# A change to a kernel

A Trainium2 kernel in raw Bass. Each change is traced through the code before it is run; then its result is given, and at the end why.

## The inputs

From the reference program:

~~~python
D_MODEL = 1024
BATCH = 1
SEQ = 256
DEPTH = 2
NSA_HEADS = 8
NSA_GROUPS = 2
NSA_HPG = NSA_HEADS // NSA_GROUPS
NSA_DK = 64
NSA_DV = 64
CMP_BLOCK = 32
CMP_STRIDE = 16
SLC_BLOCK = 64
N_SELECT = 16
WINDOW = 512
MLA_HEADS = 8
MLA_NOPE = 64
MLA_ROPE = 32
MLA_V = 64
MLA_Q_RANK = 384
MLA_KV_RANK = 256
ROPE_THETA = 10000.0
D_FF = 2816
N_MOD = 9
Q_BLOCK = 128
NORM_EPS = 1e-6
IN_SPLITS = (
    NSA_HEADS * NSA_DK,
    NSA_GROUPS * NSA_DK,
    NSA_GROUPS * NSA_DV,
    NSA_GROUPS * NSA_DK,
    NSA_GROUPS * NSA_DV,
    NSA_GROUPS * NSA_DK,
    NSA_GROUPS * NSA_DV,
    3 * NSA_HEADS,
    MLA_Q_RANK,
    MLA_KV_RANK,
    MLA_ROPE,
    2 * D_MODEL,
)
IN_TOTAL = sum(IN_SPLITS)
N_MIXERS = 2
N_A_LAYERS = (DEPTH + 1) // 2
N_B_LAYERS = DEPTH // 2
RMS_EPS = 1e-6
LRU_WIDTH = D_MODEL
LRU_HEADS = 4
LRU_BLOCK = LRU_WIDTH // LRU_HEADS
CONV_WIDTH = 4
LRU_C = 8.0
RWKV_HEAD = 64
RWKV_HEADS = D_MODEL // RWKV_HEAD
DECAY_LORA = 64
AAA_LORA = 64
GATE_LORA = 128
def setup_inputs(seed=0):
    out = dict(first_inputs(seed))
    for name, value in second_inputs(seed + 1).items():
        if name != "x":
            out[name + "_2"] = value
    return out
def setup_inputs(seed=0):
    import zlib
    import numpy as np
    out = dict(_drawn_inputs(seed))
    spreads = {}
    factors = {'cmpk_pe': 3.374,
     'mla_q_norm': 8.0,
     'mla_kv_norm': 5.332,
     'a_conv_b_2': 2.81,
     'a_gate_b_2': 8.0,
     'b_w1_2': 8.0,
     'b_w2_2': 8.0,
     'b_a0_2': 2.907,
     'b_a1_2': 2.999,
     'b_a2_2': 3.08,
     'b_gn_b_2': 33.685,
     'a_b_in_2': 3.126,
     'b_gn_g_2': 2.667}
    for name, (base, spread) in spreads.items():
        noise = np.random.default_rng([zlib.crc32(name.encode()), seed]).standard_normal(out[name].shape)
        drawn = base * np.exp(spread * noise) if base else spread * noise
        out[name] = __import__('jax').numpy.asarray(drawn.astype(out[name].dtype))
    for name, factor in factors.items():
        out[name] = (out[name] * factor).astype(out[name].dtype)
    return out
~~~

## The kernel

This version passes the check below. Parts that the changes do not touch are left out, as marked.

~~~python
import numpy as np
import concourse.bass as bass
from concourse import mybir
from contextlib import ExitStack
F32 = mybir.dt.float32
F32R = mybir.dt.float32r
ALU = mybir.AluOpType
ACT = mybir.ActivationFunctionType
AX = mybir.AxisListType
P = 128
D = 1024
S = 256
KD = D // P
QT = S // P
DEPTH = 2
DFF = 2816
KF = DFF // P
NMOD = 9
HEADS = 8
GROUPS = 2
HPG = HEADS // GROUPS
DK = 64
CMP_BLOCK, CMP_STRIDE = 32, 16
NCMP = S // CMP_STRIDE - CMP_BLOCK // CMP_STRIDE + 1
NOPE, ROPE = 64, 32
QH = NOPE + ROPE
# ... lines 27 to 29 left out
EPS = 1e-6
# ... lines 31 to 35 left out
RH, RN = 16, 64
# ... lines 37 to 43 left out
E_HALF = float(np.exp(-0.5))
# ... lines 45 to 51 stand in the diff
AHEAD = SPLITS - 1
def constant_columns():
# ... lines 54 to 58 left out
    half = ROPE // 2
# ... lines 60 to 89 left out
def packed(parts):
    at, n = {}, 0
    for k, w in parts:
        at[k] = (n, n + w)
# ... lines 94 to 97 left out
DELTA = ["before", "upto", "eye", "levels", "within"]
# ... lines 99 to 105 stand in the diff
            ("w0", KD), ("a0", KD), ("k_k", KD), ("k_a", KD), ("r_k", KD), ("gn_g", KD), ("gn_b", KD)]
VEC_AT, VEC_W = packed(VEC_COLS)
def bcast(x, n):
    return x.unsqueeze(len(x.shape)).broadcast_to((*x.shape, n))
# ... lines 110 to 112 left out
class Ledger:
# ... lines 114 to 117 left out
        self.taken = 0
    def sem(self, name):
        if name not in self.sems:
            self.sems[name] = self.ctx.enter_context(self.nc.semaphore(name))
        return self.sems[name]
    def did(self, name, key, also=(), by=1):
        kind = "bank_filled" if name.endswith("_raw") or name in FILLED else name
        self.counts[kind] = self.counts.get(kind, 0) + by
        for event in ((name, key), *also):
            assert event not in self.events, event
            self.events[event] = (kind, self.counts[kind], self.taken)
        return self.sem(kind), by
    def of(self, name, key):
        if self.seen is None:
            return self.sem("first_writing"), 1
        sem, count, taken = self.seen[(name, key)]
        if (name, key) in self.events:
            taken = self.events[(name, key)][2]
        if not self.fixed:
            self.taken = max(self.taken, taken)
        return self.sem(sem), count
def program(nc, dram, out, seen, stream):
    ctx = ExitStack()
    with ctx:
        led = Ledger(nc, ctx, seen)
        did, of = led.did, led.of
        order = []
        kinds, split_no = [], {}
        def ahead(taken):
            last, n, cut = None, max(taken - 1, 0), 0
            while n < len(kinds):
                if n >= taken and (cut == AHEAD or last is not None and n - last >= RING):
                    break
                if last is None and kinds[n] != "ada":
                    last = n
                cut += n >= taken and kinds[n] == "cut"
                n += 1
            return n
        def sb(name, shape, dtype=F32):
            return ctx.enter_context(nc.sbuf_tensor(name, shape, dtype))
# ... lines 158 to 160 left out
        ring = sb("weight_ring", [P, RING, CW])
        w_lo = nc.alloc_sbuf_tensor_at("weight_lower", [P, RING, CW], F32R, offset=ring_at)
        w_hi = sb("weight_upper", [P, SPLITS, CW], F32R)
        X = sb("x_t", [P, KD, S])
# ... lines 165 to 168 left out
        xn_hl = [xn_hi, sb("xn_lower", [P, KD, S], F32R)]
# ... lines 170 to 176 stand in the diff
        nmax = sb("nmax", [P, 2, HPG])
        den = sb("den", [P, 2, HPG])
        stat = sb("stat", [P, 4, QT * RH])
# ... lines 180 to 191 left out
        def parts(name, *starts, n=KD):
# ... lines 193 to 203 left out
        v_mla = tall(QT, HEADS * DK)
# ... lines 205 to 211 left out
        rope_tmp = take(2 * S)
# ... lines 213 to 219 stand in the diff
        qh = hid[:, MERGE:MERGE + HEADS, :]
# ... lines 221 to 275 left out
        def vec(name, i=0, n=1):
            a = VEC_AT[name][0]
            return vecs[:, a + i:a + i + n]
        def mods(l, seg, k, n=1):
# ... lines 280 to 283 left out
        ident, ones = const("ident"), const("ones")
# ... lines 285 to 294 left out
        PV_OF = {u: i for i, pv in enumerate(PV) for u in pv[3]}
        MERGES_FIRST = 4
        def merge_bank(m):
# ... lines 298 to 323 stand in the diff
                    sp.wait_ge(*of("weights_used", n - RING))
                sp.dma_start(ring[:, n % RING, 0:w], dram[name][i][:, 0:w]).then_inc(
                    led.sem(f"weights_in_{n % RING}"), 16)
            sp.wait_ge(*of("x_final", ((DEPTH - 1, 5), KD - 1)))
            sp.dma_start(out, X[:, :, :]).then_inc(*did("out_stored", 0, by=16))
            sp.wait_ge(*of("out_stored", 0))
        @block.tensor
        def _(pe):
            led.taken, led.fixed = 0, True
            readers = {}
            def refill(*banks):
                for b in banks:
                    for event in readers.pop(b, ()):
                        pe.wait_ge(*of(*event))
            def take_chunk(name, i, w, kind):
                order.append((name, i, w))
                kinds.append(kind)
                led.taken = len(order)
                return len(order) - 1
# ... lines 343 to 353 left out
            def arrived(name, i, w=CW):
                n = take_chunk(name, i, w, "whole")
                pe.wait_ge(led.sem(f"weights_in_{n % RING}"), 16 * (n // RING + 1))
                return ring[:, n % RING, 0:w], ("weights_used", n)
            def mm(o, w, r, first, last):
                return nc.tensor.matmul(o, w, r, start=first, stop=last)
            turn = [0]
            def next_bank(n=4):
                turn[0] += 1
# ... lines 363 to 401 stand in the diff
                pe.wait_ge(*of("squares", (n, k)))
# ... lines 403 to 420 left out
            def project(name, i, x, done, readers_of, b=None):
                w, *used = cut(name, i)
                b = next_bank() if b is None else b
                for k in range(KD):
                    mn = mm3(cols(b), w, k, [part[:, k, :] for part in x], k == 0, k == KD - 1)
# ... lines 426 to 433 stand in the diff
                        mn = mm3(cols(b), w, k, [part[:, k, :] for part in x], k == 0, k == KD - 1)
                        if k == KD - 1:
# ... lines 436 to 449 stand in the diff
                        if m % TILES == 0:
                            wc, *used = cut(name, i0 + m // TILES)
                        if f == 0 and hidden is not None:
# ... lines 453 to 458 left out
                        elif ends:
# ... lines 460 to 482 stand in the diff
                done = "in_raw"
                items = [("w_in", l * 29 + i, (done, (l, i)), [("latent", (l, i)), ("squares", (("m", l), i))])
# ... lines 485 to 491 stand in the diff
                        for i in range(a, b):
                            pe.wait_ge(*of("squares", (("m", l), i)))
                            mn = mm(bank[:, 4 + t, c:c + 1], wk[:, i, t * P:(t + 1) * P],
                                    ones[:, 0:1], i == a, i == b - 1)
# ... lines 496 to 501 stand in the diff
                for c in range(4):
                    mn = mm(cols(4, P, c * P), ones, diag[:, c, :], True, True)
                mn.then_inc(*did("rstd", ("m", l)))
                readers[4] = [("rstd_read", ("m", l))]
# ... lines 506 to 511 stand in the diff
                        for t, b in ((0, b0), (1, b1)):
                            mm(cols(b, TOKW - ROPE), xn[:, k, t * P:(t + 1) * P],
# ... lines 514 to 517 left out
                    mn.then_inc(*did("tok_raw", (l, c), also=[used]))
# ... lines 519 to 522 left out
                refill(6, 7)
                if l == 0:
                    pe.wait_ge(*of("w2_in", 0))
# ... lines 526 to 531 stand in the diff
                            for i in range(CMP_STRIDE):
                                mn = mm(bank[0:DK, 6 + g, v * CMP_STRIDE:v * CMP_STRIDE + NCMP],
# ... lines 534 to 536 left out
                        mn.then_inc(*did("cmp_raw", (l, v, c), also=[used]))
                readers[6] = [("cmp_hidden", (l, 0))]
# ... lines 539 to 544 stand in the diff
                    for e in range(2):
                        h = 2 * p2 + e
                        for k in range(KKV):
                            mn = mm(bank[0:DK, b, e * S:(e + 1) * S],
                                    w[:, k * 512 + h * DK:k * 512 + (h + 1) * DK],
                                    latent_n[:, KQ + k, :], k == 0, k == KKV - 1)
# ... lines 551 to 556 stand in the diff
                    for k in range(KKV):
                        mn = mm(cols(b, 512), latent_n[:, KQ + k, t * P:(t + 1) * P],
                                w[:, k * 512:(k + 1) * 512], k == 0, k == KKV - 1)
                    mn.then_inc(*did("uv_raw", (l, t), also=[used] if t == 1 else []))
# ... lines 561 to 575 left out
                for p2 in range(HEADS // 2):
                    b = next_bank()
                    for e in range(2):
                        for k in range(KQ):
                            if m % TILES == 0:
                                w, used = arrived("w_uq", l * 3 + m // TILES, TILES * QH)
# ... lines 582 to 595 left out
                mm(bank[rr, b, 0:S], const("rot")[rr, :], rope_k[rr, :], True, True).then_inc(
# ... lines 597 to 649 left out
                def unit_values(i):
# ... lines 651 to 660 left out
                    for j in range(HPG):
                        parts = []
# ... lines 663 to 697 left out
                for c in range(4):
                    for name, x, first in (("w_a", oa_hl, 0), ("w_b", ob_hl, 4)):
# ... lines 700 to 703 left out
                        for e in range(2):
                            f = 2 * c + e
                            b = next_bank()
                            for k in range(4):
                                j = e * 4 + k
                                mn = mm3(cols(b), w, j, [part[:, k, :] for part in x], k == 0, k == 3)
                            mn.then_inc(*did(name + "_raw", (l, f), also=used if e else []))
# ... lines 711 to 719 stand in the diff
                ffn(3 * l + 2, l, "ffn2", 3 * l + 2, 3 * l + 3)
# ... lines 721 to 726 left out
            def recurrent(i):
# ... lines 728 to 731 left out
                for g in range(2):
                    for h in range(LRU_HEADS):
                        for e in range(2):
# ... lines 735 to 744 left out
                            mn.then_inc(*did("lru_gate_raw", (g, f), also=used if f % 4 == 3 else []))
# ... lines 746 to 749 left out
            def mem_keys(i):
                for f in range(KD):
                    w, used = arrived("c_w_kv", i * KD + f)
# ... lines 753 to 757 left out
                    mn.then_inc(*did("mem_k_raw", (i, f), also=[used]))
                    readers[b] = [("mem_k", (i, f))]
                    held["mem_k_raw", (i, f)] = b
            def mem_values(i):
                for e in range(2):
                    bs = [2 * e, 2 * e + 1]
                    refill(*bs)
                    for k in range(KD):
                        if k % 2 == 0:
                            w, used = arrived("c_w_v", (i * 2 + e) * KD // 2 + k // 2)
# ... lines 768 to 770 left out
                        if k == KD - 1:
                            mn.then_inc(*did("mem_v_raw", (i, e), also=[used]))
                        elif k % 2:
                            mn.then_inc(*did("chunk_used", (i, "v", e, k), also=[used]))
# ... lines 775 to 847 left out
            def delta_mixer(i):
# ... lines 849 to 852 left out
                for j, wd in ((3, RN), (4, RN), (5, P)):
                    w, used = arrived("lora1", j - 3, KD * wd)
# ... lines 855 to 862 left out
                    w, used = arrived("lora2", j - 3)
# ... lines 864 to 882 left out
            def delta_core():
# ... lines 884 to 892 left out
                for n in range(4):
                    q, b = n // 2, 4 * (1 - n % 2)
                    refill(*range(b, b + 4))
                    for j in range(4):
                        k = 4 * (n % 2) + j
                        for m, src in enumerate((bt, kt_)):
                            for e in range(2):
                                ts = slice(q * P + e * CH, q * P + (e + 1) * CH)
                                for p in range(2):
                                    at = j % 2 * S + m * P
# ... lines 903 to 907 left out
                def in_pairs(b, lhs, rhs, q, done, w=CH):
                    n = 512 // w
                    half = RH // 2
# ... lines 911 to 1012 left out
                def through(c, lhs, rhs, b, done):
# ... lines 1014 to 1019 left out
                    mn.then_inc(*did(done, c))
# ... lines 1021 to 1038 left out
            for i in range(DEPTH):
# ... lines 1040 to 1050 left out
                if i + 1 < DEPTH:
                    squares_of_two((i + 1, 0))
        @block.vector
# ... lines 1054 to 1060 stand in the diff
                    worked[0] = n + 1
                    if kinds[n] == "cut":
                        j = split_no[n]
                        dve.wait_ge(*of("weight_upper", j))
                        V.tensor_tensor(w_lo[:, n % RING, :], ring[:, n % RING, :],
                                        w_hi[:, j % SPLITS, :].bitcast(F32), ALU.subtract).then_inc(
# ... lines 1067 to 1102 stand in the diff
                    last = V.tensor_scalar(root[:, 0, t:t + 1], bank[:, 4 + t, 0:1], 1.0 / cnt, EPS,
                                           ALU.mult, ALU.add)
                    last.then_inc(*did("mean", (n, t), also=[("mean_square", n)] if t else []))
# ... lines 1106 to 1110 left out
                                    ALU.mult).then_inc(*did("diag", (n, t), also=[("rstd_diag", n)] if t else []))
# ... lines 1112 to 1117 stand in the diff
                            *did(event, (n, k), also=[("rstd_read", n)] if k == KD - 1 else []))
                    if k >= LAG and event == "scaled":
                        lower(xn_hl, k - LAG, xn[:, k - LAG, :], ("normed_upper", (n, k - LAG)),
                              ("normed_lower", (n, k - LAG)))
            def squares_add(n, k):
# ... lines 1123 to 1126 left out
                V.tensor_tensor(src[:, 0, :], src[:, 0, :], src[:, k, :], ALU.add).then_inc(
                    *did("squares_added", (n, k)))
            def residual(s, gain, n):
                for f in range(KD):
                    dve.wait_ge(*due("down_raw", (s, f)))
                    b = held["down_raw", (s, f)]
                    V.scalar_tensor_tensor(X[:, f, :], cols(b), gain(f), X[:, f, :], ALU.mult,
                                           ALU.add).then_inc(*did("residual", (s, f)))
                    if f >= 2:
                        squares_add(n, f - 1)
            def ffn(s, l, which, norm):
# ... lines 1138 to 1147 left out
            def mix(l, s, norm):
# ... lines 1149 to 1151 left out
                for v in range(2):
                    dve.wait_ge(*due("kv", (l, v)))
                    x = kv_t[:, v, :].rearrange("p (n i) -> p i n", i=CMP_STRIDE)
                    for c in range(2):
                        a = c * CMP_STRIDE
                        pe_ = vec("pe", (l * 2 + v) * CMP_BLOCK + a, CMP_STRIDE)
                        V.tensor_tensor(blocks_pe[:, v, a:a + CMP_STRIDE, :], x[:, :, c:c + NCMP],
                                        bcast(pe_, NCMP), ALU.add).then_inc(
# ... lines 1160 to 1162 left out
                for t in range(QT):
                    for c, cnt in enumerate((QRANK, KVRANK)):
                        last = V.tensor_scalar(root[:, 0, 2 * c + t:2 * c + t + 1],
                                               bank[:, 4 + t, c:c + 1], 1.0 / cnt, EPS, ALU.mult, ALU.add)
                        last.then_inc(*did("mean", (n, t, c), also=[("mean_square", n)] if t + c == 2 else []))
# ... lines 1168 to 1272 left out
                for c in range(4):
                    for name in ("w_a", "w_b"):
                        for e in range(2):
# ... lines 1276 to 1284 left out
                            else:
# ... lines 1286 to 1288 left out
                                V.tensor_tensor(xn[:, f, :], xn[:, f, :], silu[:, e, :], ALU.add).then_inc(
                                    *did("merged", (s, f)))
                                if f:
                                    lower(xn_hl, f - 1, xn[:, f - 1, :], ("merged_upper", (s, f - 1)),
# ... lines 1293 to 1319 stand in the diff
                dve.wait_ge(*due("rstd", n))
# ... lines 1321 to 1328 left out
            def added(n, gain, event="x_added"):
# ... lines 1330 to 1334 left out
                for k in range(KD):
                    dve.wait_ge(*due("mixed_n", (n, k)))
                    V.tensor_tensor(X[:, k, :], X[:, k, :], t_out[:, k, :], ALU.add).then_inc(
# ... lines 1338 to 1341 left out
            def step(ins, also=()):
# ... lines 1343 to 1420 left out
            def delta_mixer(i):
# ... lines 1422 to 1489 left out
                def used(name, m, out_t, src, op):
# ... lines 1491 to 1517 left out
            def delta_core():
# ... lines 1519 to 1527 left out
                    V.tensor_tensor(of_heads(lak, n), ps[:, 1, 0], mask("before"), ALU.mult).then_inc(
                        *did("mats_part", (n, 0)))
# ... lines 1530 to 1574 left out
                for c in (1, 2):
# ... lines 1576 to 1578 left out
                    at = lambda x: x.rearrange("p (b k) t -> p b k t", b=2)
# ... lines 1580 to 1584 left out
                    V.tensor_tensor(state[:, c + 1], state[:, c + 1], gain_w[:, c], ALU.add).then_inc(
                        *did("state", c + 1))
                    if c == 1:
                        ts = slice(3 * CH, 4 * CH)
                        dve.wait_ge(*due("y_read_raw", 3))
                        V.tensor_tensor(y_read[:, :, ts], chunk_bank(7), ar[:, 1, :, ts], ALU.add).then_inc(
                            *did("y_read", 3))
                for c in range(1, NCH):
# ... lines 1593 to 1598 left out
                    V.tensor_tensor(x, ps, x, ALU.add).then_inc(
# ... lines 1600 to 1634 left out
            work_ahead(len(kinds))
        @block.scalar
# ... lines 1637 to 1643 stand in the diff
                    worked[0] = n + 1
                    if kinds[n] == "cut":
                        j = split_no[n]
                        act.wait_ge(led.sem(f"weights_in_{n % RING}"), 16 * (n // RING + 1))
                        if j >= SPLITS:
                            act.wait_ge(*of("cut_used", j - SPLITS))
                        A.activation(w_hi[:, j % SPLITS, :], ring[:, n % RING, :], ACT.Copy).then_inc(
                            *did("weight_upper", j))
# ... lines 1652 to 1658 stand in the diff
                A.activation(dst[0][:, k, :], src, ACT.Copy).then_inc(*did(*done))
            def squares(n, ready):
                for k in range(KD):
                    if ready is not None:
                        act.wait_ge(*due(*ready(k)))
                    A.activation(sq[:, k, :], X[:, k, :], ACT.Square).then_inc(*did("squares", (n, k)))
            def root_of(n, w=2):
                act.wait_ge(*due("mean_square", n))
                A.activation(root[:, 1, 0:w], root[:, 0, 0:w], ACT.Sqrt).then_inc(*did("root", n))
            def shift(n, sh):
                for k in range(KD):
                    act.wait_ge(*due("scaled", (n, k)))
                    A.activation(xn[:, k, :], xn[:, k, :], ACT.Identity, bias=sh(k)).then_inc(
                        *did("normed", (n, k)))
                    upper(xn_hl, k, xn[:, k, :], ("normed", (n, k)), ("normed_upper", (n, k)))
            def ffn(s):
                for f in range(KF + 1):
                    if f < KF:
# ... lines 1677 to 1679 left out
                        A.activation(silu[:, f % 2, :], cols(held["gate_raw", (s, f)]), ACT.Silu).then_inc(
# ... lines 1681 to 1684 left out
            def mix(l, s):
# ... lines 1686 to 1770 left out
                for f in range(KD):
# ... lines 1772 to 1782 stand in the diff
                    shift(n, lambda k: mods(l, 3 * s3, k))
                    if n == 0:
                        act.dma_start(attn_consts, dram["attn_consts"]).then_inc(
                            *did("attn_consts_in", 0, by=16))
                        act.dma_start(w2[:, :, :], dram["w2"]).then_inc(*did("w2_in", 0, by=16))
# ... lines 1788 to 1793 left out
            def squares2(n, src, ready):
                for k in range(KD):
                    if ready is not None:
                        act.wait_ge(*due(*ready(k)))
                    A.activation(t_sq[:, k, :], src[:, k, :], ACT.Square).then_inc(*did("squares", (n, k)))
            def evac(raw, key, dst, done, func=ACT.Copy, ps=None, **more):
                act.wait_ge(*due(raw, key))
                A.activation(dst, cols(held[raw, key]) if ps is None else ps, func, **more).then_inc(
# ... lines 1802 to 1959 left out
            act.dma_start(slot[10], dram["mem"]).then_inc(*did("mem_in", 0, by=16))
# ... lines 1961 to 1985 left out
            work_ahead(len(kinds))
        @block.gpsimd
        def _(pool):
# ... lines 1989 to 2007 stand in the diff
                    w = 1 if p2 < 0 else 2
                    pool.wait_ge(*of("rot_raw", (l, p2)))
                    x = rope_k[rr, :].rearrange("p (h t) -> p h t", h=1) if p2 < 0 else qh[rr, 2 * p2:2 * p2 + 2, :]
                    G.tensor_tensor(x, x, bcast_mid(const("cos")[rr, :], w), ALU.mult).then_inc(
                        *did("rope_cos", (l, p2)))
                    if p2 == 0:
                        pool.wait_ge(*of("rope_k", l))
                        G.tensor_copy(kh[rr, :, :], bcast_mid(rope_k[rr, :], HEADS)).then_inc(*did("k_mla", l))
                for u in range(NU):
                    kind, g, q = UNITS[u]
                    w = width(kind, q)
# ... lines 2019 to 2025 stand in the diff
                    G.tensor_tensor(kt_, kt_, k_t, ALU.mult).then_inc(*did("k_scaled", 0))
                    for n in range(4):
                        pool.wait_ge(*of("lab", n))
                    for n in range(LEVELS):
                        for q in range(QT):
# ... lines 2031 to 2034 left out
                            G.tensor_tensor(mi[:, q], lab[:, q], bcast_mid(lv, RH), ALU.mult).then_inc(
                                *did("level", (n, q)))
                for q in range(QT):
                    pool.wait_ge(*of("mem_rden", (i, q)))
                    G.tensor_tensor(sc2[:, q], sc2[:, q], bcast(den[:, q, :], S), ALU.mult).then_inc(
                        *did("mem_probs", (i, q)))
    return led.events, order
def tiles(w):
    k, f = w.shape
    t = w.reshape(k // P, P, f // P, P).transpose(2, 0, 1, 3)
    return np.ascontiguousarray(t.reshape(-1, TILES, P, P).transpose(0, 2, 1, 3)).reshape(-1, P, CW)
def columns(v):
    return v.reshape(-1, P).T
def laid_out(x):
# ... lines 2049 to 2055 left out
    d["x"] = a["x"][0].T.reshape(KD, P, S).transpose(1, 0, 2)
    d["consts"] = np.concatenate([CONSTS[k] for k in CONSTS if k not in ATTN + DELTA], 1)
    d["delta_consts"] = np.concatenate([CONSTS[k] for k in DELTA], 1)
# ... lines 2059 to 2065 stand in the diff
             "mem_norm_2", "a_conv_w_2", "a_conv_b_2", "a_b_in_2", "a_gate_b_2", "a_lambda_2",
             "a_b_out_2", "b_mu_2", "b_w0_2", "b_a0_2", "b_k_k_2", "b_k_a_2", "b_r_k_2",
# ... lines 2068 to 2074 stand in the diff
    d["w_in"] = each(lambda l: tiles(np.concatenate(
        [w[l][:, cq], w[l][:, ckv], w[l][:, kc], w[l][:, vc], w[l][:, ks], w[l][:, kw],
# ... lines 2077 to 2108 left out
def build(scrap, nc, shapes):
    seen, stream = None, []
    for target in (*scrap, nc):
        dram = {k: target.dram_tensor(k + "_dram", s, F32, kind="ExternalInput").ap()
# ... lines 2113 to 2125 left out
~~~

## The check

Each version is built for the chip and then run in the instruction-level simulator with its race detector on. The run must end, and the outputs must be finite and agree with the reference within bounds. A version can fail by a data race, a semaphore race, a deadlock, NaN or inf, wrong values, a read of memory that it has not written, or a refusal by the build. The simulator fills memory that was never written with NaN and refuses most reads of bytes that still belong to an earlier tile.

## Change 1, to the kernel above

~~~diff
--- before.py
+++ after.py
@@ -45,7 +45,7 @@
 HEAP = 112 * 256
 TILES = 8
 CW = TILES * P
-RING = 9
+RING = 8
 SPLITS = 4
 FIRST = 3
 LAG = 2
@@ -99,7 +99,7 @@
 CONST_AT, CONST_W = packed([(k, v.shape[1]) for k, v in CONSTS.items() if k not in ATTN + DELTA])
 ATTN_AT, ATTN_W = packed([(k, CONSTS[k].shape[1]) for k in ATTN])
 DELTA_AT, DELTA_W = packed([(k, CONSTS[k].shape[1]) for k in DELTA])
-VEC_COLS = [("b_ada", DEPTH * NMOD * KD), ("c", KD), ("final_norm", KD),
+VEC_COLS = [("b_ada", DEPTH * NMOD * KD), ("final_norm", KD),
             ("mla_q_norm", DEPTH * KQ), ("mla_kv_norm", DEPTH * KKV), ("pe", DEPTH * 2 * CMP_BLOCK),
             ("ln", DEPTH * 6 * KD), ("mem_norm", KD), ("conv_w", CONV * KD), ("conv_b", KD),
             ("b_in", 2 * KD), ("gate_b", 2 * KD), ("lam", KD), ("b_out", KD), ("mu", 6 * KD),
@@ -170,7 +170,7 @@
         consts = sb("consts", [P, CONST_W])
         vecs = sb("vecs", [P, VEC_W])
         mod = sb("mod", [P, DEPTH * NMOD * KD])
-        c_act = sb("c_act", [P, KD])
+        c_rows = sb("c_rows", [P, D])
         silu = sb("silu", [P, 2, S])
         root = sb("root", [P, 4, 4])
         diag = sb("diag", [P, 4, P])
@@ -213,7 +213,6 @@
         rope_k = take(S)
         attn_consts = take(ATTN_W)
         bank = ctx.enter_context(nc.psum_tensor("banks", [P, 8, 512], F32))
-        ada_part = v_mla[:, :, :].rearrange("p a (b c) -> p (a b) c", c=P)
         hid = arena.rearrange("p (k t) -> p k t", t=S)
         hid_hl = parts("hidden", 0, KF * S, n=KF)
         gm = hid[:, 0:MERGE, :]
@@ -298,26 +297,16 @@
             return 4 + m if m < MERGES_FIRST else 7 - PV_OF[m - MERGES_FIRST] % 2
         def width(kind, q):
             return NCMP if kind == "cmp" else (q + 1) * P
-        ADA = [(0, i) for i in range(NMOD * KD)] + [(1, i) for i in range(NMOD * KD)]
-        ADA_PARTS = [(a * KD, b * KD, bk) for a, b, bk in (
-            (0, 2, 6), (2, 3, 7), (3, 8, 6), (8, 9, 7), (9, 12, 6), (12, 18, 7))]
-        ADA_AT = {0: (1, 2), 2: (3, 4), 3: (5,)}
-        FFN_STEPS = KF + KD - 2
-        def ada_chunks(s, step):
-            if s not in ADA_AT:
-                return []
-            a, b = ADA_PARTS[ADA_AT[s][0]][0], ADA_PARTS[ADA_AT[s][-1]][1]
-            at = [min(a + (b - a) * n // FFN_STEPS, b) for n in (step, step + 1)]
-            return [(i, part) for i in range(*at) for part in ADA_AT[s]
-                    if ADA_PARTS[part][0] <= i < ADA_PARTS[part][1]]
+        ADA_AT = {0: (2, 3, 4), 1: (5, 6, 7), 2: (8, 9, 10), 3: (11, 12, 13), 4: (14, 15, 16), 5: (17,)}
+        ADA_STEPS = {0: KF + 4, 1: 23, 2: KF + 4, 3: KF + 4, 4: 23, 5: KF}
+        ADA_FIRST = [seg * KD + k for k in range(KD) for seg in (1, 0)]
         slot_of = {}
-        beside = [i for i in range(2 * NMOD * KD) if i >= ADA_PARTS[0][1] or i % 2]
-        beside_no = {i: n for n, i in enumerate(beside)}
         held = {}
         block = ctx.enter_context(nc.Block())
         @block.sync
         def _(sp):
             led.taken = 0
+            sp.dma_start(c_rows[:, :], dram["c_rows"]).then_inc(*did("c_in", 0, by=16))
             sp.dma_start(vecs[:, :], dram["vecs"]).then_inc(*did("vecs_in", 0, by=16))
             for n, (name, i, w) in enumerate(stream):
                 if n >= RING:
@@ -363,39 +352,14 @@
                 b = (turn[0] - 1) % n
                 refill(b)
                 return b
-            def ada_first():
-                a, b, bk = ADA_PARTS[0]
-                pe.wait_ge(*of("c_act", 0))
-                for i in range(a, b + 1):
-                    if i < b and i not in beside_no:
-                        w, used = arrived("w_ada", i)
-                        for k in range(KD):
-                            mn = mm(bank[:, bk, i - a:i - a + 1], w[:, k * P:(k + 1) * P],
-                                    c_act[:, k:k + 1], k == 0, k == KD - 1)
-                        mn.then_inc(*did("ada_raw", i, also=[used]))
-                    elif i < b:
-                        slot_of[i] = take_chunk("w_ada", i, CW, "ada")
-                    if i == 2:
-                        pe.wait_ge(*of("consts_in", 0))
-                    if i - 3 in beside_no or i == b:
-                        for n in [i - 3] if i < b else [i - 3, i - 1]:
-                            ada_column(n, a, bk)
-                readers[bk] = [("mod_sum", 0)]
-            def ada_column(i, a, bk):
-                pe.wait_ge(*of("ada_part", i))
-                mm(bank[:, bk, i - a:i - a + 1], ada_part[:, beside_no[i] % 8, :], ones[:, 0:1], True, True
-                   ).then_inc(*did("ada_raw", i))
-            def ada_take(s, step):
-                for i, _ in ada_chunks(s, step):
+            def ada_take(chunks):
+                for i in chunks:
                     slot_of[i] = take_chunk("w_ada", i, CW, "ada")
-            def ada_sum(s, step):
-                for i, part in ada_chunks(s, step):
-                    a, b, bk = ADA_PARTS[part]
-                    if i == a:
-                        refill(bk)
-                    ada_column(i, a, bk)
-                    if i == b - 1:
-                        readers[bk] = [("mod_sum", part)]
+            def ada_step(s, step):
+                n = ADA_STEPS.get(s, 0)
+                if step < n:
+                    chunks = [seg * KD + k for seg in ADA_AT[s] for k in range(KD)]
+                    ada_take(chunks[len(chunks) * step // n:len(chunks) * (step + 1) // n])
             def squares_sum(n, k, kn, tts=range(QT)):
                 if k == 0:
                     refill(4, 5)
@@ -426,8 +390,9 @@
                 mn.then_inc(*did(*done, also=used))
                 readers[b] = readers_of
                 held[done] = b
-            def project_first(items, x, ready):
+            def project_first(items, x, ready, after=()):
                 took = [(*cut(name, i), next_bank(), done, readers_of) for name, i, done, readers_of in items]
+                ada_take(after)
                 for k in range(KD):
                     pe.wait_ge(*of(ready[0], (ready[1], k)))
                     for w, *used, b, done, readers_of in took:
@@ -436,14 +401,15 @@
                             mn.then_inc(*did(*done, also=used))
                             readers[b] = readers_of
                             held[done] = b
-            def project_all(items, x, ready):
+            def project_all(items, x, ready, ada=None):
                 project_first(items[:FIRST], x, ready)
-                for name, i, done, readers_of in items[FIRST:]:
+                for n, (name, i, done, readers_of) in enumerate(items[FIRST:]):
+                    ada_step(ada, n)
                     project(name, i, x, done, readers_of)
             def down(name, i0, x, kt, hidden, s, norm, reader="residual", ffn=None):
                 wc = None
                 for f in range(KD):
-                    ada_take(ffn, KF + f)
+                    ada_step(ffn, KF + f)
                     b = next_bank()
                     for k in range(kt):
                         m = f * kt + k
@@ -460,23 +426,19 @@
                             mn.then_inc(*did("chunk_used", (s, m), also=ends))
                     readers[b] = [(reader, (s, f))]
                     held["down_raw", (s, f)] = b
-                    ada_sum(ffn, KF + f - 1)
-                ada_sum(ffn, KF + KD - 1)
                 squares_of_two(norm)
             def ffn(s, l, which, norm, next_norm):
                 spread(norm)
                 def items(f):
                     return [(which + "_gate", l * KF + f, ("gate_raw", (s, f)), [("silu", (s, f))]),
                             (which + "_up", l * KF + f, ("up_raw", (s, f)), [("hidden", (s, f))])]
-                ada_take(s, 0)
-                ada_take(s, 1)
-                project_first(items(0) + items(1)[0:1], xn_hl, ("normed_lower", norm))
+                project_first(items(0) + items(1)[0:1], xn_hl, ("normed_lower", norm),
+                              ADA_FIRST[KD:] if s == 0 else ())
+                ada_step(s, 0)
                 for f in range(1, KF):
-                    if f > 1:
-                        ada_take(s, f)
+                    ada_step(s, f)
                     for name, i, done, readers_of in items(f)[f == 1:]:
                         project(name, i, xn_hl, done, readers_of)
-                    ada_sum(s, f - 1)
                 down(which + "_down", l * KF, hid_hl, KF, "hidden_lower", s, next_norm, ffn=s)
             def mix(l, s, norm, next_norm):
                 spread(norm)
@@ -485,7 +447,7 @@
                          for i in range(KQ + KKV)]
                 items += [("w_in", l * 29 + 5 + i, (done, (l, 5 + i)), [("kv" if i < 2 else "kv_attn", (l, i))])
                           for i in range(4)]
-                project_all(items, xn_hl, ("normed_lower", norm))
+                project_all(items, xn_hl, ("normed_lower", norm), s)
                 refill(4, 5)
                 for t in range(QT):
                     for c, (a, b) in enumerate(((0, KQ), (KQ, KQ + KKV))):
@@ -496,6 +458,7 @@
                 mn.then_inc(*did("square_sums", ("m", l)))
                 readers[4] = readers[5] = [("mean_square", ("m", l))]
                 for i in range(4):
+                    ada_step(s, 6 + i)
                     project("w_in", l * 29 + 9 + i, xn_hl, (done, (l, 9 + i)), [("q", (l, i))])
                 refill(4)
                 pe.wait_ge(*of("rstd_diag", ("m", l)))
@@ -506,6 +469,7 @@
                 b0, b1, b2 = next_bank(), next_bank(), next_bank()
                 at = 0
                 for c, n in enumerate((3, 3, 2)):
+                    ada_step(s, 10 + c)
                     w, used = arrived("w_tok", l * 3 + c, n * TOKW)
                     for k in range(at, at + n):
                         wk_ = w[:, (k - at) * TOKW:(k - at + 1) * TOKW]
@@ -526,6 +490,8 @@
                 for v in range(2):
                     pe.wait_ge(*of("blocks_pe", (l, v)))
                     for c in range(2):
+                        ada_step(s, 13 + 4 * v + 2 * c)
+                        ada_step(s, 14 + 4 * v + 2 * c)
                         w, used = arrived("cmp_w1", (l * 2 + v) * 2 + c)
                         for g in range(GROUPS):
                             r = slice(DK * g, DK * g + DK)
@@ -539,6 +505,7 @@
                 readers[7] = [("cmp_hidden", (l, 1))]
                 for k in range(KKV):
                     pe.wait_ge(*of("latent_n", (l, KQ + k)))
+                ada_step(s, 21)
                 w, used = arrived("w_uk", l)
                 for p2 in range(HEADS // 2):
                     b = next_bank()
@@ -551,6 +518,7 @@
                     mn.then_inc(*did("uk_raw", (l, p2), also=[used] if p2 == 3 else []))
                     readers[b] = [("k_nope", (l, p2))]
                     held["uk_raw", (l, p2)] = b
+                ada_step(s, 22)
                 w, used = arrived("w_uv", l)
                 for t in range(QT):
                     b = next_bank()
@@ -711,9 +679,10 @@
                             readers[b] = [(name + "_gated", (l, f))]
                             held[name + "_raw", (l, f)] = b
                 down("w_out", l * KD, xn_hl, KD, "merged_lower", s, next_norm)
-            ada_first()
+            pe.wait_ge(*of("consts_in", 0))
             for k in range(KD):
                 squares_sum(0, k, KD)
+            ada_take(ADA_FIRST[:KD])
             for l in range(DEPTH):
                 ffn(3 * l, l, "ffn1", 3 * l, 3 * l + 1)
                 mix(l, 3 * l + 1, 3 * l + 1, 3 * l + 2)
@@ -1054,7 +1023,7 @@
         def _(dve):
             led.taken, led.fixed = 0, False
             V = nc.vector
-            worked = [0]
+            worked, starting = [0], [True]
             def work_ahead(upto):
                 led.fixed = True
                 for n in range(worked[0], upto):
@@ -1067,36 +1036,36 @@
                             *did("weight_lower", j))
                     elif kinds[n] == "ada":
                         i = order[n][1]
-                        dve.wait_ge(*of("ada_product", i))
-                        m = beside_no[i]
-                        if m >= 8:
-                            dve.wait_ge(*of("ada_raw", beside[m - 8]))
-                        w = ring[:, n % RING, :].rearrange("p (k c) -> p c k", k=KD)
-                        V.tensor_reduce(ada_part[:, m % 8, :], w, AX.X, ALU.add).then_inc(
-                            *did("ada_part", i, also=[("weights_used", n)]))
+                        half = 0.5 if i // KD % NMOD in (2, 8) else 1.0
+                        if n == 0:
+                            dve.wait_ge(*of("c_act", 0))
+                            dve.wait_ge(*of("bias_half", 0))
+                        dve.wait_ge(led.sem(f"weights_in_{n % RING}"), 16 * (n // RING + 1))
+                        w = ring[:, n % RING, :]
+                        V.tensor_tensor_reduce(w, w, c_rows[:, :], half, vec("b_ada", i), ALU.mult, ALU.add,
+                                               mod[:, i:i + 1]).then_inc(
+                            *did("ada_mod", i, also=[("weights_used", n)]))
                 led.fixed = False
             def due(name, key):
                 event = of(name, key)
-                work_ahead(ahead(led.taken))
+                if not starting[0]:
+                    work_ahead(ahead(led.taken))
                 return event
+            def modulated(*chunks):
+                for i in chunks:
+                    work_ahead(slot_of[i] + 1)
+                    dve.wait_ge(*of("ada_mod", i))
             def lower(dst, k, src, upper, done, also=()):
                 dve.wait_ge(*due(*upper))
                 V.tensor_tensor(dst[1][:, k, :], src, dst[0][:, k, :].bitcast(F32), ALU.subtract
                                 ).then_inc(*did(*done, also=also))
-            def mod_sum(part):
-                a, b, bk = ADA_PARTS[part]
-                dve.wait_ge(*due("ada_raw", b - 1))
-                if part == 0:
-                    dve.wait_ge(*due("vecs_in", 0))
-                V.tensor_tensor(mod[:, a:b], bank[:, bk, 0:b - a], vec("b_ada", a, b - a),
-                                ALU.add).then_inc(*did("mod_sum", part))
-                dve.wait_ge(*due("mod_sum", part))
-                segs = [i for i in range(a // KD, b // KD) if i % NMOD % 3 == 1 or i % NMOD in (2, 8)]
-                for seg in segs:
-                    m = mod[:, seg * KD:(seg + 1) * KD]
-                    one = seg % NMOD % 3 == 1
-                    V.tensor_scalar(m, m, 1.0 if one else 0.5, None, ALU.add if one else ALU.mult).then_inc(
-                        *did("mod_step", seg, also=[("mod", part)] if seg == segs[-1] else []))
+            def bias_steps():
+                dve.wait_ge(*due("vecs_in", 0))
+                b = vec("b_ada", 0, DEPTH * NMOD * KD).rearrange("p (l s k) -> p l s k", l=DEPTH, k=KD)
+                V.tensor_scalar(b[:, :, 1::3, :], b[:, :, 1::3, :], 1.0, None, ALU.add).then_inc(
+                    *did("bias_one", 0))
+                V.tensor_scalar(b[:, :, 2::6, :], b[:, :, 2::6, :], 0.5, None, ALU.mult).then_inc(
+                    *did("bias_half", 0))
             def rstd(n, cnt=D):
                 dve.wait_ge(*due("square_sums", n))
                 for t in range(QT):
@@ -1112,6 +1081,8 @@
             def normalise(n, out_t, gain, event, ready=None):
                 dve.wait_ge(*due("rstd", n))
                 for k in range(KD + LAG):
+                    if n == 0 and k < KD:
+                        modulated(KD + k, k)
                     if k < KD:
                         V.scalar_tensor_tensor(out_t[:, k, :], X[:, k, :], gain(k), cols(4), ALU.mult,
                                                ALU.mult).then_inc(
@@ -1293,27 +1264,23 @@
                                           ("merged_lower", (s, f - 1)))
                 lower(xn_hl, KD - 1, xn[:, KD - 1, :], ("merged_upper", (s, KD - 1)),
                       ("merged_lower", (s, KD - 1)))
-            mod_sum(0)
+            bias_steps()
             rstd(0)
             for l in range(DEPTH):
                 for s3 in range(3):
                     n = 3 * l + s3
-                    if n == 0:
-                        dve.wait_ge(*due("mod", 0))
+                    seg = (l * NMOD + 3 * s3) * KD
+                    if n:
+                        modulated(*range(seg, seg + 2 * KD))
                     normalise(n, xn, lambda k: mods(l, 3 * s3 + 1, k), "scaled")
+                    starting[0] = False
                     if s3 == 1:
                         mix(l, n, n)
                     else:
                         ffn(n, l, "", n)
-                    parts = ADA_AT.get(n, ())
-                    if len(parts) == 2:
-                        mod_sum(parts[0])
-                        dve.wait_ge(*due("mod", parts[0]))
+                    modulated(*range(seg + 2 * KD, seg + 3 * KD))
                     residual(n, lambda f: mods(l, 3 * s3 + 2, f), n + 1)
                     rstd(n + 1)
-                    for part in parts[-1:]:
-                        mod_sum(part)
-                        dve.wait_ge(*due("mod", part))
             normalise(6, X, lambda k: vec("final_norm", k), "x_second")
             rstd("mem")
             def gained(n, src, dst, gain, parts):
@@ -1637,7 +1604,7 @@
         def _(act):
             led.taken = 0
             A = nc.scalar
-            worked = [0]
+            worked, starting = [0], [True]
             def work_ahead(upto):
                 led.fixed = True
                 for n in range(worked[0], upto):
@@ -1652,7 +1619,8 @@
                 led.fixed = False
             def due(name, key):
                 event = of(name, key)
-                work_ahead(ahead(led.taken))
+                if not starting[0]:
+                    work_ahead(ahead(led.taken))
                 return event
             def upper(dst, k, src, ready, done):
                 act.wait_ge(*due(*ready))
@@ -1772,11 +1740,12 @@
                     upper(xn_hl, f, xn[:, f, :], ("merged", (s, f)), ("merged_upper", (s, f)))
             act.dma_start(X[:, :, :], dram["x"]).then_inc(*did("x_in", 0, by=16))
             act.dma_start(consts[:, :], dram["consts"]).then_inc(*did("consts_in", 0, by=16))
-            act.wait_ge(*due("vecs_in", 0))
-            A.activation(c_act[:, :], vec("c", 0, KD), ACT.Silu).then_inc(*did("c_act", 0))
+            act.wait_ge(*due("c_in", 0))
+            A.activation(c_rows[:, :], c_rows[:, :], ACT.Silu).then_inc(*did("c_act", 0))
             act.wait_ge(*due("x_in", 0))
             squares(0, None)
             root_of(0)
+            starting[0] = False
             for l in range(DEPTH):
                 for s3 in range(3):
                     n = 3 * l + s3
@@ -1989,19 +1958,7 @@
             led.taken = 0
             G = nc.gpsimd
             rr = slice(NOPE, QH)
-            def ada_products(chunks):
-                for i in chunks:
-                    n = slot_of[i]
-                    pool.wait_ge(led.sem(f"weights_in_{n % RING}"), 16 * (n // RING + 1))
-                    w = ring[:, n % RING, :].rearrange("p (k c) -> p k c", k=KD)
-                    G.tensor_tensor(w, w, bcast(c_act[:, :], P), ALU.mult).then_inc(
-                        *did("ada_product", i))
-            def ada_of(s):
-                return [i for step in range(KF + KD) for i, _ in ada_chunks(s, step)]
-            pool.wait_ge(*of("c_act", 0))
-            ada_products([i for i in beside if i < ADA_PARTS[0][1]])
             for l in range(DEPTH):
-                ada_products(ada_of(3 * l))
                 if l == 0:
                     pool.wait_ge(*of("attn_consts_in", 0))
                 for p2 in range(-1, HEADS // 2):
@@ -2019,7 +1976,6 @@
                     pool.wait_ge(*of("prob_scale", (l, u)))
                     s_ = scores[:, u % 2, :, 0:w]
                     G.tensor_tensor(s_, s_, bcast(den[:, u % 2, :], w), ALU.mult).then_inc(*did("probs", (l, u)))
-                ada_products(ada_of(3 * l + 2))
             for i in range(DEPTH):
                 if i == 1:
                     pool.wait_ge(*of("b_scaled", 0))
@@ -2059,7 +2015,7 @@
     d["attn_consts"] = np.concatenate([CONSTS[k] for k in ATTN], 1)
     pe = np.stack([np.concatenate([a[n][l].T] * 2, 0) for l in L for n in ("cmpk_pe", "cmpv_pe")], 1)
     d["vecs"] = np.concatenate(
-        [columns(a["b_ada"].reshape(-1)), columns(a["c"][0]), columns(a["final_norm"]),
+        [columns(a["b_ada"].reshape(-1)), columns(a["final_norm"]),
          columns(a["mla_q_norm"].reshape(-1)), columns(a["mla_kv_norm"].reshape(-1)),
          pe.reshape(P, -1), columns(a["ln_gains_2"].reshape(-1)),
          *(columns(a[n].reshape(-1)) for n in (
@@ -2068,7 +2024,8 @@
              "b_gn_g_2", "b_gn_b_2"))], 1)
     d["w2"] = np.stack([a[n][l] for l in L for n in ("cmpk_w2", "cmpv_w2")], 1)
     each = lambda f: np.concatenate([f(l) for l in L])
-    d["w_ada"] = each(lambda l: tiles(a["w_ada"][l]))
+    d["w_ada"] = each(lambda l: a["w_ada"][l].T.reshape(-1, P, D))
+    d["c_rows"] = np.repeat(a["c"], P, 0)
     for n in ("ffn1_gate", "ffn1_up", "ffn1_down", "ffn2_gate", "ffn2_up", "ffn2_down", "w_out"):
         d[n] = each(lambda l: tiles(a[n][l]))
     w = a["w_in"]
~~~

### Trace

Step 1. The hunks in order.
- `RING` 9 to 8: `ring`, `w_lo`, and the `n % RING` semaphores `weights_in_*`.
- `VEC_COLS` loses `("c", KD)`, and `d["vecs"]` loses it too.
- `c_act` [P, 8] becomes `c_rows` [P, 1024]; `ada_part` goes.
- `ADA_PARTS`, `beside` and `ada_chunks` go; new `ADA_AT`, `ADA_STEPS`, `ADA_FIRST`; a `c_rows` DMA on sync.
- PE: `ada_first`, `ada_column`, `ada_sum` go (banks 6 and 7 no longer carry modulation); `ada_take`/`ada_step` only reserve stream slots.
- `project_first` gets `after`; `project_all` gets `ada`; `ada_step` calls are placed in `ffn`, `mix`, `down`.
- DVE: a multiply-reduce per modulation chunk into `mod[:, i]`; `bias_steps`; `modulated`; `starting`; normalise(0) waits for chunks per k.
- ACT: Silu over `c_rows`, with `starting`.
- Pool: products removed.
- Host: `w_ada` transposed, `c_rows` repeated.

Step 2. Space and host layout. The ring loses 1024*4 = 4096 bytes per partition and `c_rows` adds 4096; `c_act` and the "c" columns give back 32 each. No growth. `a["w_ada"][l].T.reshape(-1, P, D)` gives 72 blocks of [128, 1024] per layer, 1024 = CW, so chunk i, partition p holds the weights of output i*128+p. `np.repeat(a["c"], P, 0)` is [128, 1024]. The row dot product matches `columns(b_ada)`. This closes.

Step 3. Values. Segments 2 and 8 need 0.5*(Wc+b): `half` is 0.5 there and `b[:, :, 2::6, :]` halves the bias at indices 2 and 8. Segments 1, 4, 7 need +1: `1::3`. The two slices are disjoint. Is `bias_one` waited for? Only `bias_half` is; it is issued second on VectorE, whose queue the Trainium skill calls strict FIFO, and the first use waits on its completion. The reduction is fp32 in SBUF with a [P, 1] bias pointer. The exact signature of `tensor_tensor_reduce` is not printed, so its argument order stays unchecked.

Step 4. Coverage of chunks. ADA_FIRST covers segments 0 and 1. ADA_AT covers 2 to 17 once each. Steps for s=0: `ada_step(s, 0)`, f=1..21, then down KF+f for 22..25, in all 26 = KF+4. Steps for s=1: nine items less FIRST=3 gives 0..5; q projections 6..9; tok 10..12; compression 13,14 / 15,16 / 17,18 / 19,20; then 21 and 22. That is 23, as declared. s=5 has KF=22 steps, 0..21. `down` in `mix` passes ffn=None, giving zero steps. Every `slot_of[i]` asked by `modulated` exists.

Step 5. Start-up waits. The first stream entry is ADA_FIRST[0], so kinds[0] is "ada" and `n == 0` does take the `c_act` and `bias_half` waits. `c_act` follows `c_in` on ACT, and `bias_half` follows `vecs_in`. The sync engine issues both DMAs before the stream, so nothing there waits in a circle.

Step 6. Stream order at the start. ADA_FIRST = [8, 0, 9, 1, 10, 2, 11, 3, 12, 4, 13, 5, 14, 6, 15, 7]. The first eight take n = 0..7. Then `ffn(0, ...)` calls `project_first` with three items: three `cut` chunks, n = 8, 9, 10. After them `ada_take(after)` takes ADA_FIRST[8:]: chunk 12 at n=11, 4 at 12, 13 at 13, 5 at 14, 14 at 15, 6 at 16, 15 at 17, 7 at 18.

Step 7. First trips of `normalise(0)`. k=0 calls `modulated(8, 0)`: n=0 and 1. Scaled (0,0) follows. k=1: n=2, 3. k=2: n=4, 5, then `lower` for k=0 waits for `normed_upper` (0,0) from ACT. ACT first runs `ahead(8)`: n=7 is ada, n=8, 9, 10 are cuts, and cut reaches AHEAD=3, so it returns 11. It needs chunks 8, 9, 10 in ring slots 0, 1, 2, which need `weights_used` 0, 1, 2. VectorE gave those at k=0 and k=1. ACT goes on. k=3: n=6, 7. No block so far.

Step 8. Middle trips. k=4: `modulated(12, 4)` works up to n=12. The three cuts need `weight_upper` 0..2, which ACT has done; n=11 and 12 sit in slots 3 and 4 after uses 3 and 4. k=5: n=13, 14 in slots 5 and 6. All load.

Step 9. k=6: `modulated(14, 6)`: n=15 is in slot 7 after use 7, fine. Chunk 6 is n=16, slot 0. Sync reaches `sp.wait_ge(*of("weights_used", n - RING))` with n - RING = 8. Who signals use 8? Chunk 8 is the first cut. The printed VectorE line for a cut signals only `did("weight_lower", j)` and ACT's only `weight_upper`; neither carries `weights_used`. The body of `cut` is left out, but its `*used` is attached in `project_first` by `mn.then_inc(*did(*done, also=used))`, inside the branch for k == KD-1. The lower part `w_lo[:, n % RING, :]`, by its `offset=ring_at`, lies in the ring, so PE must indeed hold the slot until its last product.

Step 10. When does PE reach k=7 of `project_first`? The loop does `pe.wait_ge(*of(ready[0], (ready[1], k)))` with ready = ("normed_lower", 0), k outermost. So the last product of chunk 8 needs `normed_lower` (0, 7). That is written by `lower` at loop index 9 of `normalise`, after scaled (0, 7), hence after k=6 passes `modulated(14, 6)`.
The cycle: VectorE at k=6 waits `weights_in_0` >= 16*3 for n=16; sync waits for use 8; use 8 waits for PE at k=7; PE waits for VectorE's `normed_lower` (0, 6) and (0, 7).

Step 11. Can anything break it? Could the load of n=16 go elsewhere? No: slots are n % 8 and sync issues in order. Could scaled (0, 6) skip segment 0? It needs only segment 1 (n=15), but `modulated(KD + k, k)` handles both before the multiply. Even without chunk 6, k=7 needs n=17 in slot 1, held by cut 9. Three ring slots held by cuts leave five for the eight chunks that must arrive before `normed_lower` (0, 7). `starting` only suppresses read-ahead and does not alter this.

Step 12. Other places, briefly. Write of `w` in place by VectorE, then the refill waits on `weights_used` attached to that same instruction: ordered. `c_rows` is never rewritten after Silu. Removing bank 6 and 7 readers leaves no `mod_sum` event waited for in the printed lines. Pool no longer touches the ring.

Step 13. Weighing. Layout, arithmetic and coverage close. The cycle in steps 9 and 10 is independent of timing: it arises in the first layer's first normalisation on every schedule. The only unseen lines are those of `cut`, and the printed VectorE and ACT lines leave PE as the sole signaller of use 8. The forecast is that the run stops in a deadlock before any output is stored.

Verdict before the run: it deadlocks (chance of passing: 6 in 100).

### Result

The version deadlocked.

~~~text
DeadlockException: Deadlock detected!
simulate(): machine quiescent with 50 timeline(s) still parked — deadlock:
  core 0 I-100: parked on SemWait { wait: SyncWait { sync_type: semaphore, id: 111, ant_name: Some("bank_filled"), wait_mode: sem_ge_imm, wait_value: Some(3), wait_reg: None }, receive_overhead_ns: 0 }
  core 0 I-1705: parked on SemWait { wait: SyncWait { sync_type: semaphore, id: 119, ant_name: Some("normed_lower"), wait_mode: sem_ge_imm, wait_value: Some(5), wait_reg: None }, receive_overhead_ns: 29 }
~~~

## Trying a fix

Step 10's cycle: I-1705, PE awaiting `normed_lower` 5, is (0, 4), behind `modulated(14, 6)`; I-100, `bank_filled` 3, is likely sync awaiting `weights_used` 8 through `gate_raw`. Repair: at most five modulation chunks behind the three cuts, and their uppers loadable before `normalise(0)`'s first `lower`.

~~~diff
--- before.py
+++ after.py
@@ -434,5 +434,5 @@
                             (which + "_up", l * KF + f, ("up_raw", (s, f)), [("hidden", (s, f))])]
                 project_first(items(0) + items(1)[0:1], xn_hl, ("normed_lower", norm),
-                              ADA_FIRST[KD:] if s == 0 else ())
+                              ADA_FIRST[KD + FIRST:] if s == 0 else ())
                 ada_step(s, 0)
                 for f in range(1, KF):
@@ -683,5 +683,5 @@
             for k in range(KD):
                 squares_sum(0, k, KD)
-            ada_take(ADA_FIRST[:KD])
+            ada_take(ADA_FIRST[:KD + FIRST])
             for l in range(DEPTH):
                 ffn(3 * l, l, "ffn1", 3 * l, 3 * l + 1)
~~~

Cuts become n = 11 to 13 and modulation chunks 14 to 18. Loads 14 to 18 need only uses 6 to 10, all VectorE's. ScalarE's first read-ahead needs uses 3 to 5, which VectorE gives by k=2, before its first `lower` waits. Moving all sixteen forward would block there. The total stays 19 entries and no space is added. The risk is a later fault in the stream that this stop hid, or numerics not yet checked. Chance of passing: 77 in 100.

The patched version passed the check.

By the printed lines n = 14 to 18 now reuse slots that VectorE frees, and the pass agrees with that; the patched version was not run on a chip. It cures the fault and keeps the change, giving up the chance to queue the first cuts behind eight chunks. The repair's second condition, "their uppers loadable before `normalise(0)`'s first `lower`", is needed only while ScalarE reads ahead there. By the printed waits, ScalarE could instead hold its read-ahead back until after `shift(0)` if all sixteen modulation chunks stood before the cuts. In the patched order that would block, because VectorE waits for the three `weight_upper` events before it reaches n = 14. Neither variant was run. The body of `cut` stays unseen.

## Why change 1 failed

The rule is that a ring slot's next load must not be needed by the work that lets the slot's holder finish. It comes from sync's in-order loads with a wait for use n - RING. Before the change, `ada_first` took all sixteen chunks of `ADA_PARTS[0]` ahead of the first cuts, and `mod_sum(0)` came before `normalise(0)`. The code's waits decide the case. A chip would hang too: the Trainium skill's page Debugging Trainium Hangs lists unsatisfiable semaphore waits as a cause.

The trace in hindsight. The forecast before the run was right. Steps 9 and 10 decided it.

Step 10 is false in one detail: "PE waits for VectorE's `normed_lower` (0, 6) and (0, 7)". PE parks earlier, at (0, 4), because `LAG = 2` puts the lowering of k=4 in iteration 6, after the blocked call.

Step 13 says that "The only unseen lines are those of `cut`"; that is false, since other parts, such as the body of `spread`, are left out too. Step 9 rested partly on the left-out body of `cut`, and the message fits its reading. Step 3's doubt about the signature of `tensor_tensor_reduce` stopped neither the build nor the values: the patched version leaves that call alone and passed. The runs named no second fault.

To carry over. When loads are reordered in a shared ring, list for each load the entry that previously held its slot, and check that this entry's release does not depend, through any engine, on the data being loaded. Count the producer's lag and any engine's read-ahead too.
